# A change to a kernel

A Trainium2 kernel in raw Bass for eight cores. Each change is traced through the code before it is run; then its result is given, and at the end why.

## The inputs

From the reference program:

~~~python
D_MODEL = 1024
BATCH = 8
SEQ = 2048
DEPTH = 1
N_ATTN_HEADS = 8
HEAD_DIM = 64
D_ATTN = N_ATTN_HEADS * HEAD_DIM
D_POOL = D_MODEL - D_ATTN
POOL_WINDOWS = (2, 4, 8, 16)
N_POOL_GROUPS = len(POOL_WINDOWS)
POOL_GROUP_DIM = D_POOL // N_POOL_GROUPS
D_MIX = D_ATTN + D_POOL
D_IN_PROJ = 3 * D_ATTN + D_POOL
MOBA_BLOCK = 256
MOBA_TOPK = 3
Q_CHUNK = 128
ROPE_THETA = 10000.0
D_FF = ((8 * D_MODEL // 3 + 127) // 128) * 128
CONV_WIDTH = 3
RMS_EPS = 1e-6
NEG_INF = -1e30
kernel_name = "hybrid_moba_pool_convffn_layer"
def setup_inputs(seed: int = 0) -> dict:
    key = jax.random.key(seed)
    ks = jax.random.split(key, 16)
    f32 = jnp.float32
    def nrm(k, shape, scale):
        return jax.random.normal(k, shape, f32) * scale
    return {
        "x": nrm(ks[0], (BATCH, SEQ, D_MODEL), 1.0),
        "norm_mix_pre": 1.0 + nrm(ks[1], (DEPTH, D_MODEL), 0.05),
        "w_in": nrm(ks[2], (DEPTH, D_MODEL, D_IN_PROJ), D_MODEL ** -0.5),
        "w_pool": nrm(ks[3], (DEPTH, N_POOL_GROUPS, POOL_GROUP_DIM, POOL_GROUP_DIM), POOL_GROUP_DIM ** -0.5),
        "b_pool": nrm(ks[4], (DEPTH, D_POOL), 0.01),
        "pool_scale": 1.0 + nrm(ks[5], (DEPTH, D_POOL), 0.1),
        "w_out": nrm(ks[6], (DEPTH, D_MIX, D_MODEL), D_MIX ** -0.5),
        "norm_mix_post": 1.0 + nrm(ks[7], (DEPTH, D_MODEL), 0.05),
        "norm_ffn_pre": 1.0 + nrm(ks[8], (DEPTH, D_MODEL), 0.05),
        "w_up": nrm(ks[9], (DEPTH, D_MODEL, 2 * D_FF), D_MODEL ** -0.5),
        "conv_w": nrm(ks[10], (DEPTH, CONV_WIDTH, 1, 2 * D_FF), CONV_WIDTH ** -0.5),
        "conv_b": nrm(ks[11], (DEPTH, 2 * D_FF), 0.01),
        "w_down": nrm(ks[12], (DEPTH, D_FF, D_MODEL), D_FF ** -0.5),
        "norm_ffn_post": 1.0 + nrm(ks[13], (DEPTH, D_MODEL), 0.05),
    }
~~~

## The kernel

This version passes the check below. Parts that the changes do not touch are left out, as marked.

~~~python
import heapq
import numpy as np
from contextlib import ExitStack
import concourse.bass as bass
import concourse.mybir as mybir
from concourse.bass_utils import run_bass_kernel_spmd
from concourse.alu_op_type import AluOpType as ALU
F32 = mybir.dt.float32
BF16 = mybir.dt.bfloat16
AF = mybir.ActivationFunctionType
AX = mybir.AxisListType
S = 2048
D = 1024
NT = 16
NG = 4
H = 8
DH = 64
DFF = 2816
NPAIR = 22
NEG = -30000.0
EPS = 1e-6
SCALE = DH ** -0.5
COMPUTE = ("pe", "act", "dve", "pool")
P_ATT, P_PREP, P_SEC1, P_FFN = 0, 1000000, 2000000, 3000000
class Buf:
    def __init__(self, excl=False):
        self.w = []
        self.r = []
        self.pw = []
        self.excl = excl
    def rd(self):
        return self.w + self.r if self.excl else list(self.w)
    def wr_new(self):
        deps = self.r + self.w
        self.pw = deps
        self.w = []
        self.r = []
        return list(deps)
    def wr_more(self):
        return list(self.pw)
    def all(self):
        return self.r + self.w
class Sched:
    LAT = {("act", "pe"): 0.145, ("dve", "pe"): 0.145, ("pool", "pe"): 0.145, ("pe", "act"): 0.3, ("pe", "dve"): 0.272,
           ("act", "dve"): 0.102, ("act", "pool"): 0.15, ("dve", "act"): 0.093, ("dve", "pool"): 0.143,
           ("pool", "act"): 0.147, ("pool", "dve"): 0.102, ("act", "act"): 0.087, ("dve", "dve"): 0.104,
           ("pool", "pool"): 0.148}
    RATE = 300000.0
    CAST = 230000.0
    def __init__(self, nc, st):
        self.nc = nc
        self.st = st
        self.streams = {e: [] for e in COMPUTE + ("sp",)}
        self.sems = {e: st.enter_context(nc.semaphore("s_" + e)) for e in COMPUTE}
        self.dsem = {}
        self.order = 0
        self.base = 0
    def _collect(self, eng, rd, wr, wp, deps):
        ds = list(deps)
        for b in rd:
            ds += b.rd()
        for b in wr:
            ds += b.wr_new()
        for b in wp:
            ds += b.wr_more()
            if eng == "pe":
                ds += [h for h in b.w if h["eng"] == "pe"]
        return ds
    def _add(self, o, raw, rd, wr, wp, prio=None):
        seen = set()
        o["raw"] = [d for d in raw if id(d) not in seen and not seen.add(id(d))]
        o["idx"] = self.order
        o["prio"] = self.base + self.order if prio is None else prio
        self.order += 1
        self.streams[o["eng"]].append(o)
        for b in rd:
            b.r.append(o)
        for b in list(wr) + list(wp):
            b.w.append(o)
        return o
    @staticmethod
    def cost(eng, n, kind):
        if eng == "pe":
            return max(n, 60) / 2400.0 + 0.0025, n / 2400.0
        if eng == "act":
            occ = 0.051 + n / 1200.0
            if kind == "acc":
# ... lines 88 to 105 left out
        return 0.06, 0.06
    def op(self, eng, fn, rd=(), wr=(), wp=(), deps=(), n=512, kind=None):
        raw = self._collect(eng, rd, wr, wp, deps)
        occ, dur = self.cost(eng, n, kind)
        o = dict(fn=fn, kind="op", sig=False, seq=0, eng=eng, cost=occ, dur=dur)
        return self._add(o, raw, rd, wr, wp)
    def dma(self, queue, key, pairs, rd=(), wr=(), wp=(), deps=(), nbytes=524288, cast=False, prio=None):
        raw = self._collect(queue, rd, wr, wp, deps)
        if key not in self.dsem:
            self.dsem[key] = [self.st.enter_context(self.nc.semaphore("d_" + key)), 0]
        o = dict(kind="dma", key=key, sig=False, seq=0, eng=queue, ndma=len(pairs), nbytes=nbytes, cast=cast,
                 fn=lambda e: [e.dma_start(out=o_, in_=i_) for (o_, i_) in pairs],
                 cost=(0.62 if queue == "pool" else 0.45) * len(pairs))
        return self._add(o, raw, rd, wr, wp, prio)
    def schedule(self):
        ops = [o for s in self.streams.values() for o in s]
# ... lines 122 to 124 left out
        for o in ops:
            for d in o["raw"]:
                users[id(d)].append(o)
            remaining[id(o)] = len(o["raw"])
            ready[id(o)] = 0.0
# ... lines 130 to 138 left out
        for _ in range(len(ops)):
# ... lines 140 to 150 left out
            t, _, e = best
            while wait[e] and wait[e][0][0] <= t + 1e-9:
                c = heapq.heappop(wait[e])
                heapq.heappush(avail[e], c[1:])
# ... lines 155 to 162 left out
            self.est = max(self.est, fin)
            out[e].append(o)
            for u in users[id(o)]:
                if o["kind"] == "dma":
# ... lines 167 to 179 left out
    def emit(self, block):
        self.schedule()
        for e, s in self.streams.items():
            for o in s:
                best = {}
                o["deps"] = []
                for d in o["raw"]:
                    if d["kind"] == "dma":
                        o["deps"].append(d)
                    elif not (d["eng"] == "pe" and e == "pe"):
                        if d["eng"] not in best or best[d["eng"]]["pos"] < d["pos"]:
                            best[d["eng"]] = d
                for d in best.values():
                    d["sig"] = True
                    o["deps"].append(d)
        keyq = {}
        for e, s in self.streams.items():
# ... lines 197 to 228 left out
        block.gpsimd(make("pool"))
        block.scalar(make("act"))
        block.vector(make("dve"))
        block.tensor(make("pe"))
LAST = {}
def build():
    nc = bass.Bass("TRN2", target_bir_lowering=False)
    def din(name, shape):
        return nc.dram_tensor(name, list(shape), F32, kind="ExternalInput").ap()
# ... lines 238 to 254 left out
    out_d = nc.dram_tensor("out", [S, D], F32, kind="ExternalOutput").ap()
    x1_d = nc.dram_tensor("x1s", [S, D], F32, kind="Internal").ap()
    with ExitStack() as st:
        MEM = st.enter_context(nc.sbuf_tensor("MEM", [128, 53184], F32))
        top = [0]
        def carve(n):
            a = top[0]
            top[0] += n
            assert top[0] <= 53184, top[0]
            return a
        def f32v(a, n):
            return MEM[:, a:a + n]
        def b16v(a, n):
            return MEM[:, a:a + n].bitcast(BF16)
        aWIN, aKT, aQT, aVA, aHY = carve(8192), carve(8192), carve(4096), carve(6144), carve(8192)
        aXS, aXN, aRP, aST, aGP, aPL, aPT = carve(4096), carve(1024), carve(4096), carve(1536), carve(1024), carve(2816), carve(2048)
        wqk = [b16v(aWIN + i * 1024, 1024).rearrange("p (c n) -> p c n", c=8) for i in range(4)]
        wvu = [b16v(aWIN + 4096 + i * 2048, 2048).rearrange("p (c n) -> p c n", c=8) for i in range(2)]
# ... lines 273 to 276 left out
        KT = [b16v(aKT + i * 2048, 2048).rearrange("p (h n) -> p h n", h=8) for i in range(4)]
        wst = [f32v(a, 2048).rearrange("p (c n) -> p c n", c=8) for a in (aKT + 2048, aKT + 4096, aKT + 6144, aQT + 2048)]
        QT = [b16v(aQT + i * 2048, 2048).rearrange("p (h n) -> p h n", h=8) for i in range(2)]
        gbuf = [b16v(aQT + i * 512 if i < 4 else (aKT + (i - 4) * 512 if i < 20 else aQT + 2048 + (i - 20) * 512), 512)
                for i in range(NPAIR)]
        VA = b16v(aVA, 6144).rearrange("p (t r n) -> p t r n", t=NT, r=4)
        wd = [b16v(aVA + c * 512 if c < 12 else aWIN + (c - 12) * 512, 512) for c in range(NPAIR)]
        HY = b16v(aHY, 8192).rearrange("p (c n) -> p c n", c=8)
# ... lines 285 to 289 left out
        stg = [[b16v(aST + i * 512 + s * 256, 256) for s in range(2)] for i in range(3)]
        tden = [f32v(aGP + i * 512, 512) for i in range(2)]
        g_fpost = f32v(aGP, 1024)
        poolA = b16v(aPL, 768).rearrange("p (a g n) -> p a g n", a=3, g=4)
        wpool = b16v(aPL + 768, 256).rearrange("p (g n) -> p g n", g=4)
        uring = b16v(aPL + 1024, 1280).rearrange("p (t n) -> p t n", t=5)
        diffs = [b16v(aPL + 2304 + i * 256, 256) for i in range(2)]
        PT = [b16v(aPT + i * 256, 256) for i in range(4)]
# ... lines 298 to 316 left out
        MBT = MEM[0:64, aGM:aGM + 256].bitcast(BF16)
        aT8 = carve(256)
        top8 = f32v(aT8, 256).rearrange("p (a j) -> p a j", j=8)
        MB = b16v(carve(128), 128)
# ... lines 321 to 323 left out
        corr = f32v(aHL + 88, 88).rearrange("p (c k) -> p c k", c=44)
        PS = [st.enter_context(nc.psum_tensor("ps%d" % i, [128, 1024], F32)) for i in range(4)]
        bk = [PS[i // 2][:, (i % 2) * 512:(i % 2) * 512 + 512] for i in range(8)]
        bkh = [b.bitcast(BF16) for b in bk]
        bank = [Buf(excl=True) for _ in range(8)]
        block = st.enter_context(nc.Block())
        sc = Sched(nc, st)
        op, dma = sc.op, sc.dma
        B = {}
        def buf(name):
            if name not in B:
                B[name] = Buf()
            return B[name]
        def W(first, b):
            return dict(wr=[b]) if first else dict(wp=[b])
        sc.base = P_PREP
        dma("act", "c0", [(gcol, gcol_d)], wr=[buf("gcol")], nbytes=4096)
        dma("act", "c1", [(mk, mk_d), (colp, colp_d), (hm, hm_d)], wr=[buf("c1")], nbytes=60000)
        dma("pool", "cst", [(cst, idtri_d)], wr=[buf("cst")], nbytes=131072, cast=True)
        op("pool", lambda e: e.memset(mhalf, -0.5), wr=[buf("mhalf")], n=1, kind="set")
        op("dve", lambda e: e.memset(MEM[64:72, aQT:aQT + 2048], 0.0), wr=[buf("QTm0")], n=1950)
        ones = float(np.array([0x3F803F80], np.uint32).view(np.float32)[0])
        def va_ones(half, deps=()):
            op("dve", lambda e: e.memset(MEM[:, aVA + 3072 * half:aVA + 3072 * half + 3072].rearrange(
                "p (a n) -> p a n", n=96)[:, :, 32:64], ones), wr=[buf("VAones%d" % half)], deps=deps, n=1024)
        va_ones(0)
        op("dve", lambda e: e.memset(kmD, 0.0), wr=[buf("kmD")], n=128)
        def load_x(tt, deps=()):
            s = tt % 4
            dma("sp", "fx%d" % s, [(xs[s], x_d[tt * 128:(tt + 1) * 128, :])], wr=[buf("xs%d" % s)], deps=deps)
        def load_rope(G, deps=()):
            s = G % 2
            dma("sp", "rp%d" % s, [(rpt[s], rope_d[G])], wr=[buf("rp%d" % s)], deps=deps)
        xsrc = {}
        for tt in range(NT):
            xsrc[tt] = (xs[tt % 4], buf("xs%d" % (tt % 4)))
        for i in range(3):
            xsrc[4 + i] = (f32v(aVA + 3072 + 1024 * i, 1024), buf("x%d" % (4 + i)))
        def first_x(tt):
            return dma("sp", "xf%d" % tt, [(xsrc[tt][0], x_d[tt * 128:(tt + 1) * 128, :])], wr=[xsrc[tt][1]])
        WCH = [("qk", i) for i in range(4)] + [("vu", i) for i in range(4)]
        def load_w(n):
            kind, i = WCH[n]
            src = w_qk_d[i] if kind == "qk" else w_vu_d[i]
            dma("sp", "ws%d" % (n % 4), [(wst[n % 4], src)], wr=[buf("ws%d" % (n % 4))], nbytes=1048576)
        def cast_w(n):
            kind, i = WCH[n]
            st_, sb = wst[n % 4], buf("ws%d" % (n % 4))
            for c in range(8):
                dst = wqk[i][:, c, :] if kind == "qk" else wvu[i // 2][:, c, (i % 2) * 256:(i % 2) * 256 + 256]
                db = buf("wqk%d" % i) if kind == "qk" else buf("wvu%d" % (i // 2))
                first = c == 0 and (kind == "qk" or i % 2 == 0)
                if c % 2 == 0:
                    op("dve", lambda e, c=c, dst=dst: e.tensor_scalar(out=dst, in0=st_[:, c, :], scalar1=gcol[:, c:c + 1],
                                                                      scalar2=None, op0=ALU.mult),
                       rd=[sb, buf("gcol")], n=300, kind="x2", **W(first, db))
                else:
                    op("act", lambda e, c=c, dst=dst: e.activation(out=dst, in_=st_[:, c, :], func=AF.Copy,
                                                                   scale=gcol[:, c:c + 1]),
                       rd=[sb, buf("gcol")], n=256, kind="sb", **W(first, db))
        for tt in range(4):
            first_x(tt)
        load_w(0)
        dma("sp", "rp0", [(rpt[0], rope_d[0])], wr=[buf("rp0")])
        for n in range(1, 4):
            load_w(n)
        for tt in range(4, 7):
            first_x(tt)
        dma("sp", "rp1", [(rpt[1], rope_d[1])], wr=[buf("rp1")])
        dma("pool", "c2", [(poolA, poolA_d), (wpool, w_pool_d.rearrange("g i o -> i g o"))], wr=[buf("poolc")],
            nbytes=1048576, cast=True)
        def rsqrt(i, tt):
            v, y, s = rv[i][:, tt:tt + 1], rs[i][:, tt:tt + 1], sq[i][:, tt:tt + 1]
            op("pool", lambda e: e.tensor_scalar(out=v, in0=s, scalar1=1.0 / D, scalar2=EPS, op0=ALU.mult, op1=ALU.add),
               rd=[buf("sq%d_%d" % (i, tt))], wr=[buf("rv%d_%d" % (i, tt))], kind="one")
            op("pool", lambda e: e.tensor_tensor(out=y, in0=v, in1=mhalf, op=ALU.pow),
               rd=[buf("rv%d_%d" % (i, tt)), buf("mhalf")], wr=[buf("rs%d_%d" % (i, tt))], kind="pow")
            return buf("rs%d_%d" % (i, tt))
        hT_b = [buf("hT%d" % t) for t in range(NT)]
        yT_b = [buf("yT%d" % g) for g in range(NG)]
        hT2_b = [buf("hT2_%d" % t) for t in range(NT)]
        VA_b = [buf("VA%d" % t) for t in range(NT)]
        class Ring:
            def __init__(self, ids):
                self.ids = ids
                self.n = 0
            def get(self):
                i = self.ids[self.n % len(self.ids)]
                self.n += 1
                return i
        ring = Ring(list(range(8)))
        nstg = [0]
        def prep_norm(tt, evac):
            xa, xab = xsrc[tt]
            xb = buf("xn%d" % (tt % 2))
            op("act", lambda e: e.activation(out=xn[tt % 2], in_=xa, func=AF.Square, accum_out=sq[0][:, tt:tt + 1]),
               rd=[xab], wr=[xb, buf("sq0_%d" % tt)], n=1024, kind="acc")
            rb = rsqrt(0, tt)
            op("dve", lambda e: e.tensor_scalar(out=xn[tt % 2], in0=xa, scalar1=rs[0][:, tt:tt + 1], scalar2=None, op0=ALU.mult),
               rd=[xab, rb], wr=[xb], n=1024, kind="x2")
            transposes(tt, xb, hT_b[tt], evac, ring.get())
        def transposes(tt, xb, dst_b, evac, b):
            for c in range(8):
                op("pe", lambda e, c=c: e.transpose(out=bkh[b][:, c * 128:(c + 1) * 128],
                                                    in_=xn[tt % 2][:, c * 128:(c + 1) * 128], identity=ident),
                   rd=[xb, buf("cst")], n=128, **W(c == 0, bank[b]))
            op(evac, lambda e: (e.copy if evac == "act" else e.tensor_copy)(
                out=HY[:, :, tt * 128:(tt + 1) * 128], in_=bkh[b].rearrange("p (c n) -> p c n", c=8)),
               rd=[bank[b]], wr=[dst_b], n=1024, kind=None if evac == "act" else "x2")
        def qk_unit(G, kind, hg):
            wi = (0 if kind == "k" else 2) + hg
            bb = [ring.get(), ring.get()]
            for s in range(2):
                for c in range(8):
                    op("pe", lambda e, c=c, s=s: e.matmul(bk[bb[s]], lhsT=wqk[wi][:, c, s * 128:(s + 1) * 128],
                                                          rhs=HY[:, c, G * 512:(G + 1) * 512], start=(c == 0), stop=(c == 7)),
                       rd=[buf("wqk%d" % wi)] + hT_b[4 * G:4 * G + 4], **W(c == 0, bank[bb[s]]))
            rb = buf("rp%d" % (G % 2))
            t_b = [buf("rt%d" % i) for i in range(4)]
            for i, (s, a) in enumerate(((0, 0), (0, 1), (1, 1), (1, 0))):
                op("dve", lambda e, i=i, s=s, a=a: e.tensor_tensor(out=rtmp[i], in0=bk[bb[s]], in1=rpt[G % 2][:, a, :],
                                                                  op=ALU.mult),
                   rd=[bank[bb[s]], rb], wr=[t_b[i]])
            k_ = nstg[0] % 3
            nstg[0] += 1
            sb_ = [buf("stg%d_%d" % (k_, s)) for s in range(2)]
            op("pool", lambda e: e.tensor_tensor(out=stg[k_][0], in0=rtmp[0], in1=rtmp[2], op=ALU.subtract),
               rd=[t_b[0], t_b[2]], wr=[sb_[0]])
            op("pool", lambda e: e.tensor_tensor(out=stg[k_][1], in0=rtmp[3], in1=rtmp[1], op=ALU.add),
               rd=[t_b[1], t_b[3]], wr=[sb_[1]])
            if kind == "k":
                dst, db = KT[G], buf("KT%d_%d" % (G, hg))
                alias = buf("ws%d" % (G - 1)).all() if G else []
            else:
                dst, db = QT[G % 2], buf("QT%d_%d" % (G % 2, hg))
                alias = buf("ws3").all() if G == 1 else []
            for s in range(2):
                dma("pool" if G == 0 else "sp", "sg%d%d_%d" % (G == 0, k_, s), [(dst[32 * s:32 * s + 32, 4 * hg:4 * hg + 4, :], stg[k_][s])],
                    rd=[sb_[s]], deps=alias, nbytes=131072, **W(s == 0, db))
            if kind == "k":
                for s in range(2):
                    op("dve", lambda e, s=s: e.tensor_reduce(out=ksum[:, s, :], in_=stg[k_][s].rearrange("p (j n) -> p j n", j=2),
                                                             axis=AX.X, op=ALU.add),
                       rd=[sb_[s]], wr=[buf("ksum%d" % s)])
                    op("dve", lambda e, s=s: e.tensor_tensor(
                        out=kmD[:, hg, s, :, 2 * G:2 * G + 2], in0=ksum[:, s, :].unsqueeze(1).to_broadcast([128, 4, 2]),
                        in1=hm.unsqueeze(2).to_broadcast([128, 4, 2]), op=ALU.mult),
                       rd=[buf("ksum%d" % s), buf("c1")], wp=[buf("kmD")], n=8)
            return k_
        def gating(G, ks):
            b = ring.get()
            g_v = bk[b][:, 0:256]
            first = [True]
            for i in range(4):
                for hg in range(2):
                    for s in range(2):
                        op("pe", lambda e, i=i, hg=hg, s=s: e.matmul(
                            g_v[:, i * 64 + hg * 32:i * 64 + hg * 32 + 32], lhsT=stg[ks[hg]][s][:, i * 128:(i + 1) * 128],
                            rhs=kmD[:, hg, s, :, :].rearrange("p h j -> p (h j)"), start=(s == 0), stop=(s == 1)),
                           rd=[buf("stg%d_%d" % (ks[hg], s)), buf("kmD")], n=64, **W(first[0], bank[b]))
                        first[0] = False
            def tab(a):
                return mk[:, a, 2 * G:2 * G + 2, :].unsqueeze(2).to_broadcast([128, 2, 16, 8])
            def v4(ap):
                return ap.rearrange("p (q r j) -> p q r j", q=2, r=16)
            gmb, tpb = buf("gm"), buf("top8")
            op("dve", lambda e: e.tensor_tensor(out=v4(gm), in0=v4(g_v), in1=tab(0), op=ALU.add),
               rd=[bank[b], buf("c1")], wr=[gmb], n=256)
            for r in range(32):
                op("dve", lambda e, r=r: e.max(out=top8[:, r, :], in_=gm[:, r * 8:(r + 1) * 8]),
                   rd=[gmb], n=8, **W(r == 0, tpb))
            gm3 = gm.rearrange("p (a j) -> p a j", j=8)
            op("dve", lambda e: e.tensor_tensor(out=gm3, in0=gm3, in1=top8[:, :, 2:3].to_broadcast([128, 32, 8]), op=ALU.is_ge),
               rd=[tpb], wr=[gmb], n=256)
            op("dve", lambda e: e.tensor_tensor(out=v4(gm), in0=v4(gm), in1=tab(1), op=ALU.mult), rd=[buf("c1")], wr=[gmb], n=256)
            for q in range(2):
                op("dve", lambda e, q=q: e.tensor_tensor(
                    out=MB[:, q * 128:(q + 1) * 128].rearrange("p (i j h) -> p i h j", i=2, h=8),
                    in0=gm[:, q * 128:(q + 1) * 128].rearrange("p (i h j) -> p i h j", i=2, h=8),
                    in1=mk[:, 2, 2 * G + q, :].unsqueeze(1).unsqueeze(1).to_broadcast([128, 2, 8, 8]), op=ALU.add),
                   rd=[gmb, buf("c1")], n=128, **W(q == 0, buf("MB")))
            mT = bkh[b][0:64, 512:1024]
            for i in range(4):
                op("pe", lambda e, i=i: e.transpose(out=mT[:, i * 128:(i + 1) * 128], in_=MB[:, i * 64:(i + 1) * 64],
                                                    identity=ident),
                   rd=[buf("MB"), buf("cst")], n=128, **W(i == 0, bank[b]))
            op("dve", lambda e: e.tensor_copy(out=MBT, in_=mT), rd=[bank[b]], wr=[gmb])
            dma("sp", "mbt", [(QT[G % 2][64:72, :, :], MBT)], rd=[gmb],
                wr=[buf("QTm%d" % (G % 2))], nbytes=60000)
        def vu1(tt, s):
            b = ring.get()
            for c in range(8):
                op("pe", lambda e, c=c: e.matmul(bk[b], lhsT=HY[:, c, tt * 128:(tt + 1) * 128], rhs=wvu[s][:, c, :],
                                                 start=(c == 0), stop=(c == 7)),
                   rd=[buf("wvu%d" % s), hT_b[tt]], **W(c == 0, bank[b]))
            if s == 0:
                for r in range(2):
                    op("act", lambda e, r=r: e.copy(
                        out=VA[:, tt, :, 128 * r:128 * r + 64],
                        in_=bk[b].rearrange("p (r two n) -> p r two n", two=2, n=64)[:, :, r, :]),
                       rd=[bank[b]], n=256, **W(r == 0, VA_b[tt]))
            else:
                op("act", lambda e: e.copy(out=uring[:, tt % 5, :], in_=bk[b]), rd=[bank[b]], wr=[buf("ur%d" % (tt % 5))])
        def pool_mix(G):
            yT_b[G].r = sum([hT_b[4 * G + i].all() for i in range(4)], [])
            for g in range(4):
                b = [ring.get(), ring.get()]
                for i in range(4):
                    tt = 4 * G + i
                    op("pe", lambda e, g=g, i=i, tt=tt, b=b: e.matmul(
                        bk[b[0]][:, i * 128:(i + 1) * 128], lhsT=uring[:, tt % 5, g * 128:(g + 1) * 128],
                        rhs=poolA[:, 2 if tt == 0 else 0, g, :], start=True, stop=(tt == 0)),
                       rd=[buf("ur%d" % (tt % 5)), buf("poolc")], n=128, **W(i == 0, bank[b[0]]))
                    if tt > 0:
                        op("pe", lambda e, g=g, i=i, tt=tt, b=b: e.matmul(
                            bk[b[0]][:, i * 128:(i + 1) * 128], lhsT=uring[:, (tt - 1) % 5, g * 128:(g + 1) * 128],
                            rhs=poolA[:, 1, g, :], start=False, stop=True),
                           rd=[buf("ur%d" % ((tt - 1) % 5)), buf("poolc")], wp=[bank[b[0]]], n=128)
                df = diffs[g % 2]
                op("act", lambda e, df=df, b=b: e.copy(out=df, in_=bk[b[0]]), rd=[bank[b[0]]], wr=[buf("df%d" % (g % 2))])
                op("pe", lambda e, g=g, df=df, b=b: e.matmul(bk[b[1]], lhsT=wpool[:, g, :], rhs=df, start=True, stop=True),
                   rd=[buf("df%d" % (g % 2)), buf("poolc")], wr=[bank[b[1]]])
                op("dve", lambda e, g=g, b=b: e.tensor_scalar(
                    out=HY[:, 4 + g, G * 512:(G + 1) * 512], in0=bk[b[1]], scalar1=colp[:, g:g + 1],
                    scalar2=colp[:, 4 + g:5 + g], op0=ALU.add, op1=ALU.mult),
                   rd=[bank[b[1]], buf("c1")], **W(g == 0, yT_b[G]))
        def attn(G):
            nkt = 4 * G + 4
            its = [(h, kt) for h in range(H) for kt in range(nkt)]
            N = len(its)
            def qk(n):
                h, kt = its[n]
                nd = kt - 4 * G
                c0 = max(0, nd) * 128
                b = n % 2
                op("pe", lambda e: e.matmul(bk[b][:, c0:512], lhsT=KT[kt // 4][0:72, h, (kt % 4) * 128:(kt % 4) * 128 + 128],
                                            rhs=QT[G % 2][0:72, h, c0:512], start=True, stop=(nd < 0)),
                   rd=[buf("KT%d_%d" % (kt // 4, h // 4)), buf("QT%d_%d" % (G % 2, h // 4)), buf("QTm%d" % (G % 2)),
                       buf("KTind%d" % (kt // 4))], wr=[bank[b]], n=512 - c0)
                if nd >= 0:
                    op("pe", lambda e: e.matmul(bk[b][:, c0:c0 + 128], lhsT=ident, rhs=tri, start=False, stop=True),
                       rd=[buf("cst")], wp=[bank[b]], n=128)
            qk(0)
            qk(1)
            for n in range(N):
                h, kt = its[n]
                c0 = max(0, kt - 4 * G) * 128
                b, p = n % 2, n % 4
                pb = 2 + h % 2
                op("act", lambda e, c0=c0, b=b, p=p: e.activation(out=PT[p][:, c0:512], in_=bk[b][:, c0:512], func=AF.Exp,
                                                                  scale=SCALE),
                   rd=[bank[b]], wr=[buf("PT%d" % p)], n=512 - c0)
                op("pe", lambda e, h=h, kt=kt, c0=c0, p=p, pb=pb: e.matmul(
                    bk[pb][:, c0:512], lhsT=VA[:, kt, h // 2, 64 * (h % 2):64 * (h % 2) + 128], rhs=PT[p][:, c0:512],
                    start=(kt == 0), stop=(kt == nkt - 1)),
                   rd=[buf("PT%d" % p), VA_b[kt], buf("VAones%d" % (kt // 8))], n=512 - c0, **W(kt == 0, bank[pb]))
                if n + 2 < N:
                    qk(n + 2)
                if kt == nkt - 1:
                    r = h % 2
                    v0, d0 = 64 * r, 64 * (1 - r)
                    tb, rcb, rib = buf("tden%d" % r), buf("rec%d" % r), buf("rinv%d" % r)
                    op("dve", lambda e, pb=pb, r=r, d0=d0: e.transpose(out=tden[r][d0:d0 + 64, :], in_=bk[pb][d0:d0 + 64, :]),
                       rd=[bank[pb]], wr=[tb])
                    op("dve", lambda e, r=r, v0=v0, d0=d0: e.reciprocal(
                        out=rec[v0:v0 + 64, r, :], in_=tden[r][d0:d0 + 64, :].rearrange("p (b k) -> p b k", k=32)[:, :, 0]),
                       rd=[tb], wr=[rcb], n=16, kind="x8")
                    op("dve", lambda e, r=r, v0=v0: e.transpose(
                        out=rinv[r][v0:v0 + 64, :], in_=rec[v0:v0 + 64, r, :].unsqueeze(2).to_broadcast([64, 16, 32])),
                       rd=[rcb], wr=[rib])
                    op("dve", lambda e, h=h, pb=pb, r=r, v0=v0: e.tensor_tensor(
                        out=HY[v0:v0 + 64, h // 2, G * 512:(G + 1) * 512], in0=bk[pb][v0:v0 + 64, :],
                        in1=rinv[r][v0:v0 + 64, :], op=ALU.mult),
                       rd=[bank[pb], rib], wp=[yT_b[G]])
        x1w = [None] * NT
        bulk = []
        def pair_rd(p):
            return [bank[2 * p], bank[2 * p + 1]]
        def sec1(tt):
            G, s, p = tt // 4, tt % 4, 2 + tt % 2
            load_x(tt)
            for dh in range(2):
                for c in range(8):
                    op("pe", lambda e, c=c, dh=dh: e.matmul(
                        PS[p][:, dh * 512:(dh + 1) * 512], lhsT=HY[:, c, tt * 128:(tt + 1) * 128],
                        rhs=w_out_sb[:, c, dh * 512:(dh + 1) * 512], start=(c == 0), stop=(c == 7)),
                       rd=[yT_b[G], buf("w_out%d" % dh)], **W(c == 0, bank[2 * p + dh]))
            xb, nb, xsb = buf("xn%d" % (tt % 2)), buf("n1a%d" % (tt % 2)), buf("xs%d" % s)
            op("act", lambda e: e.activation(out=xn[tt % 2], in_=PS[p][:, :], func=AF.Square, accum_out=sq[1][:, tt:tt + 1]),
               rd=pair_rd(p), wr=[xb, buf("sq1_%d" % tt)], n=1024, kind="acc")
            rb = rsqrt(1, tt)
# ... lines 615 to 619 left out
            x1w[tt] = dma("sp", "x1w%d" % s, [(x1_d[tt * 128:(tt + 1) * 128, :], xs[s])], rd=[xsb])
            op("act", lambda e: e.activation(out=xn[tt % 2], in_=xs[s], func=AF.Square, accum_out=sq[2][:, tt:tt + 1]),
               rd=[xsb], wr=[xb, buf("sq2_%d" % tt)], n=1024, kind="acc")
            rb2 = rsqrt(2, tt)
# ... lines 624 to 631 left out
        def load_wu(n):
            s = n % 4
            dma("pool", "wu%d" % s, [(wu[s], w_up_d[n % NPAIR])], wr=[buf("wu%d" % s)], deps=wu_alias[s] if n < 4 else (),
                nbytes=1048576, cast=True)
        def up_section(g, pairs, alias_tA, alias_g):
            prev = [None]
            halo_al = union(["c1"])
            for p in range(NPAIR):
                n = g * NPAIR + p
                ws = n % 4
                for half in range(2):
# ... lines 643 to 646 left out
                    for c in range(8):
                        for tb in range(2):
                            op("pe", lambda e, c=c, half=half, pr=pr, ws=ws, tb=tb: e.matmul(
# ... lines 650 to 652 left out
                               rd=[buf("wu%d" % ws)] + hT2_b[8 * g + 4 * tb:8 * g + 4 * tb + 4],
                               **W(c == 0, bank[2 * pr + tb]))
                    pb = pair_rd(pr)
                    op("act", lambda e, pr=pr, ch=ch, ts=ts: e.activation(
                        out=tA[ts], in_=PS[pr][:, :], func=AF.Identity, scale=cwb[:, ch, 2:3], bias=cwb[:, ch, 3:4]),
                       rd=pb + [buf("cwb")], wr=[tA_b[ts]], deps=alias_tA if u < 4 else (), n=1024, kind="ptr")
# ... lines 659 to 673 left out
                if g == 0:
                    load_wd(p, buf("wu%d" % ws).pw[-1:])
                def fin(n=n, p=p):
                    tg, tv = (2 * n) % 4, (2 * n + 1) % 4
                    op("act", lambda e: e.activation(out=tA[tg], in_=tA[tg], func=AF.Silu), rd=[tA_b[tg]], wr=[tA_b[tg]],
                       n=1024, kind="sb")
                    op("pool", lambda e: e.tensor_tensor(out=gbuf[p], in0=tA[tg], in1=tA[tv], op=ALU.mult),
                       rd=[tA_b[tg], tA_b[tv]], wr=[g_b[p]], deps=alias_g(p) if g == 0 else (), n=1024)
                if prev[0] is not None:
                    prev[0]()
                prev[0] = fin
            prev[0]()
        outs = []
        def down(g):
            for i in range(8):
                tt = 8 * g + i
                p, s = i % 4, tt % 4
                xsb = buf("xs%d" % s)
                dma("sp", "x%d" % s, [(xs[s], x1_d[tt * 128:(tt + 1) * 128, :])], wr=[xsb], deps=[x1w[tt]])
                order = [(dh, c) for c in range(NPAIR) for dh in range(2)] if i == 0 else \
                    [(dh, c) for dh in range(2) for c in range(NPAIR)]
                for dh, c in order:
                    op("pe", lambda e, c=c, dh=dh, i=i, p=p: e.matmul(
                        bk[2 * p + dh], lhsT=gbuf[c][:, i * 128:(i + 1) * 128], rhs=wd[c][:, dh * 512:(dh + 1) * 512],
                        start=(c == 0), stop=(c == NPAIR - 1)),
                       rd=[g_b[c], buf("wd%d" % c)], **W(c == 0, bank[2 * p + dh]))
                nb = buf("n1b%d" % (tt % 2))
                op("act", lambda e, p=p, tt=tt: e.activation(out=n1b[tt % 2], in_=PS[p][:, :], func=AF.Square,
                                                             accum_out=sq[0][:, tt:tt + 1]),
                   rd=pair_rd(p), wr=[nb, buf("sq0_%d" % tt)], deps=n1_alias, n=1024, kind="acc")
                rb = rsqrt(0, tt)
                op("dve", lambda e, p=p, tt=tt: e.scalar_tensor_tensor(
                    out=n1b[tt % 2], in0=PS[p][:, :], scalar=rs[0][:, tt:tt + 1], in1=g_fpost, op0=ALU.mult, op1=ALU.mult),
                   rd=pair_rd(p) + [rb, buf("g3")], wr=[nb], n=1024)
                op("dve", lambda e, tt=tt, s=s: e.tensor_tensor(out=xs[s], in0=n1b[tt % 2], in1=xs[s], op=ALU.add),
                   rd=[nb], wr=[xsb], n=1024)
                outs.append(dma("sp", "o%d" % s, [(out_d[tt * 128:(tt + 1) * 128, :], xs[s])], rd=[xsb]))
        def union(names):
            return sum([buf(n).all() for n in names], [])
        def prep(G):
            sc.base = P_PREP
            for tt in range(4 * G, 4 * G + 4):
                prep_norm(tt, "act" if tt < 8 and tt % 2 else "dve")
            if G == 0:
                first_x(7)
                for n in range(4):
                    cast_w(n)
                    load_w(n + 4)
                bulk.append(buf("ws3").w[-1])
            for g in ([0] if G == 0 else [1, 2, 3] if G == 1 else []):
                dma("pool", "blk%d" % g, [(KT[g][64:72, :, :], blk_d[:, g * 512:(g + 1) * 512].unsqueeze(1).to_broadcast([8, H, 512]))],
                    wr=[buf("KTind%d" % g)], deps=buf("ws%d" % (g - 1)).all() if g else [], nbytes=65536, cast=True)
            if G == 1:
                op("dve", lambda e: e.memset(MEM[64:72, aQT + 2048:aQT + 4096], 0.0), wr=[buf("QTm1")], deps=buf("ws3").all(), n=1950)
            if G == 1:
                xal = sum([xsrc[i][1].all() for i in (4, 5, 6)], [])
                for t in range(8, NT):
                    VA_b[t].r = list(xal)
                va_ones(1, xal)
            ks = []
            for kind, hg in (("k", 0), ("k", 1), ("q", 0), ("q", 1)):
                k_ = qk_unit(G, kind, hg)
                if kind == "q":
                    ks.append(k_)
            if G >= 2:
                gating(G, ks)
            for s in range(2):
                if G == 0:
                    cast_w(4 + 2 * s)
                    cast_w(5 + 2 * s)
                if G == 1 and s == 1:
                    pool_mix(0)
                for tt in range(4 * G, 4 * G + 4):
                    vu1(tt, s)
            if 1 <= G < 3:
                for tt in range(4 * G + 4, 4 * G + 8):
                    load_x(tt, bulk)
                load_rope(G + 1, bulk)
            if G > 0:
                pool_mix(G)
        prep(0)
        ring = Ring([4, 5, 6, 7])
        sc.base = P_ATT
        attn(0)
        prep(1)
        sc.base = P_ATT
        attn(1)
        prep(2)
        prep(3)
        sc.base = P_SEC1
        w_al = union(["wvu0", "wvu1"])
        w_out_v = w_out_d.rearrange("(c p) n -> p c n", p=128)
        for i in range(2):
            dma("pool", "wout%d" % i, [(w_out_sb[:, :, i * 512:(i + 1) * 512], w_out_v[:, :, i * 512:(i + 1) * 512])],
                wr=[buf("w_out%d" % i)], deps=union(["wqk%d" % i for i in range(4)]), nbytes=2097152, cast=True)
        dma("sp", "g12", [(g_post, gains_d[0]), (g_fpre, gains_d[1])], wr=[buf("g12")], deps=w_al, nbytes=1048576)
        dma("sp", "cwb", [(cwb, cwb_d)], wr=[buf("cwb")], deps=union(["top8"]), nbytes=90000)
        for i in range(2):
            buf("n1a%d" % i).r = list(w_al)
        sc.base = P_ATT
        attn(2)
        sc.base = P_SEC1
        for tt in range(8):
            sec1(tt)
        sc.base = P_ATT
        attn(3)
        dma("sp", "g3", [(g_fpost, gains_d[2])], wr=[buf("g3")], deps=union(["tden0", "tden1"]))
        wu_alias[0] = union(["poolc"])
        wu_alias[1] = union(["ur%d" % i for i in range(5)])
        pt_al = union(["PT%d" % i for i in range(4)] + ["rinv0", "rinv1"])
        wu_alias[2] = wu_alias[3] = pt_al
        sc.base = P_SEC1
        for tt in range(8, 16):
            sec1(tt)
        sc.base = P_FFN
        for n in range(4):
            load_wu(n)
        va_al = union(["VA%d" % t for t in range(NT)] + ["VAones0", "VAones1"])
        wo_al = union(["w_out0", "w_out1", "g12"])
        w_down_v = w_down_d.rearrange("(c p) n -> p c n", p=128)
        rp_al = union(["rp0", "rp1"] + ["rt%d" % i for i in range(4)])
        q_al = [union(["QT%d_0" % s, "QT%d_1" % s, "QTm%d" % s]) for s in range(2)]
        k_al = union(["KT%d_%d" % (g, h) for g in range(NG) for h in range(2)] + ["KTind%d" % g for g in range(NG)])
        def alias_g(p):
            return q_al[0] if p < 4 else (k_al if p < 20 else q_al[1])
        def pairs(u):
            return u % 2 if u < 10 else (u - 10) % 4
        def load_wd(c, dep=()):
            dma("pool", "wd%d" % c, [(wd[c], w_down_v[:, c, :])], wr=[buf("wd%d" % c)],
                deps=(va_al if c < 12 else wo_al) + list(dep), cast=True)
        n1_alias = ()
        for i in range(2):
            buf("n1b%d" % i).r = buf("n1a%d" % i).all()
        up_section(0, pairs, rp_al, alias_g)
        hb, cb_ = buf("halo"), buf("corr")
        op("pool", lambda e: e.tensor_tensor(out=corr[:, :, 0], in0=halo[:, :, 1], in1=cwb[:, :, 1], op=ALU.mult),
           rd=[hb, buf("cwb")], wr=[cb_], n=44)
        op("pool", lambda e: e.tensor_tensor(out=corr[:, :, 1], in0=halo[:, :, 1], in1=cwb[:, :, 0], op=ALU.mult),
           rd=[hb, buf("cwb")], wp=[cb_], n=44)
        op("pool", lambda e: e.tensor_tensor(out=halo[:, :, 0], in0=halo[:, :, 0], in1=cwb[:, :, 0], op=ALU.mult),
           rd=[buf("cwb")], wr=[hb], n=44)
# ... lines 815 to 819 left out
        op("sp", lambda e: e.nop(), deps=outs)
        sc.emit(block)
        LAST["sched"] = sc
    return nc
def host_prep(inputs):
# ... lines 825 to 827 left out
    w_qk = np.empty((4, 128, 8, 256), f)
    for i, (off, hg) in enumerate(((512, 0), (512, 1), (0, 0), (0, 1))):
        for s in range(2):
            for h in range(4):
                a = off + (4 * hg + h) * 64 + 32 * s
                w_qk[i, :, :, s * 128 + h:s * 128 + 128:4] = wi4[:, :, a:a + 32].transpose(1, 0, 2)
    w_vu = np.stack([wi4[:, :, 1024 + 256 * i:1280 + 256 * i].transpose(1, 0, 2) for i in range(4)])
# ... lines 835 to 881 left out
_NC_CACHE = {}
def kernel(**inputs):
    shared = host_prep(inputs)
    x = np.asarray(inputs["x"], np.float32)
    if "nc" not in _NC_CACHE:
        _NC_CACHE["nc"] = build()
    nc = _NC_CACHE["nc"]
    in_maps = [dict(shared, x=np.ascontiguousarray(x[b])) for b in range(8)]
    res = run_bass_kernel_spmd(nc, in_maps, core_ids=list(range(8)))
    return np.stack([r["out"] for r in res.results], axis=0).astype(np.float32)
~~~

## The check

Each version is built for the chip and then run in the instruction-level simulator with its race detector on. The run must end, and the outputs must be finite and agree with the reference within bounds. A version can fail by a data race, a semaphore race, a deadlock, NaN or inf, wrong values, a read of memory that it has not written, or a refusal by the build. The simulator fills memory that was never written with NaN and refuses most reads of bytes that still belong to an earlier tile.

## Change 1, to the kernel above

~~~diff
--- before.py
+++ after.py
@@ -359,9 +359,10 @@
             xsrc[tt] = (xs[tt % 4], buf("xs%d" % (tt % 4)))
         for i in range(3):
             xsrc[4 + i] = (f32v(aVA + 3072 + 1024 * i, 1024), buf("x%d" % (4 + i)))
+        xsrc[7] = (f32v(aGP, 1024), buf("x7"))
         def first_x(tt):
             return dma("sp", "xf%d" % tt, [(xsrc[tt][0], x_d[tt * 128:(tt + 1) * 128, :])], wr=[xsrc[tt][1]])
-        WCH = [("qk", i) for i in range(4)] + [("vu", i) for i in range(4)]
+        WCH = [("qk", i) for i in (0, 2, 1, 3)] + [("vu", i) for i in range(4)]
         def load_w(n):
             kind, i = WCH[n]
             src = w_qk_d[i] if kind == "qk" else w_vu_d[i]
@@ -387,7 +388,7 @@
         dma("sp", "rp0", [(rpt[0], rope_d[0])], wr=[buf("rp0")])
         for n in range(1, 4):
             load_w(n)
-        for tt in range(4, 7):
+        for tt in range(4, 8):
             first_x(tt)
         dma("sp", "rp1", [(rpt[1], rope_d[1])], wr=[buf("rp1")])
         dma("pool", "c2", [(poolA, poolA_d), (wpool, w_pool_d.rearrange("g i o -> i g o"))], wr=[buf("poolc")],
@@ -710,52 +711,65 @@
                 outs.append(dma("sp", "o%d" % s, [(out_d[tt * 128:(tt + 1) * 128, :], xs[s])], rd=[xsb]))
         def union(names):
             return sum([buf(n).all() for n in names], [])
-        def prep(G):
+        def norms(G):
             sc.base = P_PREP
             for tt in range(4 * G, 4 * G + 4):
-                prep_norm(tt, "act" if tt < 8 and tt % 2 else "dve")
-            if G == 0:
-                first_x(7)
-                for n in range(4):
-                    cast_w(n)
-                    load_w(n + 4)
-                bulk.append(buf("ws3").w[-1])
+                prep_norm(tt, "act" if tt < 4 and tt % 2 else "dve")
+        def qk_all(G):
             for g in ([0] if G == 0 else [1, 2, 3] if G == 1 else []):
                 dma("pool", "blk%d" % g, [(KT[g][64:72, :, :], blk_d[:, g * 512:(g + 1) * 512].unsqueeze(1).to_broadcast([8, H, 512]))],
                     wr=[buf("KTind%d" % g)], deps=buf("ws%d" % (g - 1)).all() if g else [], nbytes=65536, cast=True)
             if G == 1:
                 op("dve", lambda e: e.memset(MEM[64:72, aQT + 2048:aQT + 4096], 0.0), wr=[buf("QTm1")], deps=buf("ws3").all(), n=1950)
-            if G == 1:
-                xal = sum([xsrc[i][1].all() for i in (4, 5, 6)], [])
-                for t in range(8, NT):
-                    VA_b[t].r = list(xal)
-                va_ones(1, xal)
             ks = []
-            for kind, hg in (("k", 0), ("k", 1), ("q", 0), ("q", 1)):
+            for kind, hg in (("k", 0), ("q", 0), ("k", 1), ("q", 1)):
                 k_ = qk_unit(G, kind, hg)
                 if kind == "q":
                     ks.append(k_)
-            if G >= 2:
-                gating(G, ks)
-            for s in range(2):
-                if G == 0:
-                    cast_w(4 + 2 * s)
-                    cast_w(5 + 2 * s)
-                if G == 1 and s == 1:
-                    pool_mix(0)
-                for tt in range(4 * G, 4 * G + 4):
-                    vu1(tt, s)
-            if 1 <= G < 3:
-                for tt in range(4 * G + 4, 4 * G + 8):
-                    load_x(tt, bulk)
-                load_rope(G + 1, bulk)
-            if G > 0:
-                pool_mix(G)
-        prep(0)
+            return ks
+        def next_x(G):
+            for tt in range(4 * G, 4 * G + 4):
+                load_x(tt, bulk)
+            load_rope(G, bulk)
+        def vu(G, s):
+            for tt in range(4 * G, 4 * G + 4):
+                vu1(tt, s)
+        def prep(G):
+            norms(G)
+            ks = qk_all(G)
+            gating(G, ks)
+            vu(G, 0)
+            vu(G, 1)
+            if G < 3:
+                next_x(G + 1)
+            pool_mix(G)
+        norms(0)
+        for n in range(4):
+            cast_w(n)
+            load_w(n + 4)
+        bulk.append(buf("ws3").w[-1])
+        qk_all(0)
+        norms(1)
+        for n in range(4, 8):
+            cast_w(n)
+        xal = sum([xsrc[i][1].all() for i in (4, 5, 6)], [])
+        for t in range(8, NT):
+            VA_b[t].r = list(xal)
+        for i in range(2):
+            buf("tden%d" % i).r = xsrc[7][1].all()
+        va_ones(1, xal)
         ring = Ring([4, 5, 6, 7])
+        qk_all(1)
+        vu(0, 0)
         sc.base = P_ATT
         attn(0)
-        prep(1)
+        sc.base = P_PREP
+        vu(1, 0)
+        vu(0, 1)
+        pool_mix(0)
+        vu(1, 1)
+        next_x(2)
+        pool_mix(1)
         sc.base = P_ATT
         attn(1)
         prep(2)
~~~

### Trace

1. Diff in order.
- Hunk 1: `xsrc[7] = (f32v(aGP, 1024), buf("x7"))` moves the source of token tile 7 from `xs[3]` to the tden area. `WCH` becomes qk 0, 2, 1, 3, then vu 0..3.
- Hunk 2: `first_x` runs for tiles 4..7 before rp1.
- Hunk 3: `prep` splits into `norms`, `qk_all`, `next_x`, `vu`. Units run k0, q0, k1, q1. Evacuation on ACT happens only for odd tiles below 4.
- Top level: the order is norms(0), casts 0..3, qk_all(0), norms(1), casts 4..7, `va_ones(1)`, Ring [4..7], qk_all(1), vu(0,0), attn(0), vu(1,0), vu(0,1), pool_mix(0), vu(1,1), next_x(2), pool_mix(1), attn(1).

2. x7 in aGP. `tden = [f32v(aGP + i * 512, 512)...]` covers the same 1024 words. The DMA writes under x7, and the Square and the scale in `prep_norm(7)` read it. After norms(1), `buf("tden%d" % i).r = xsrc[7][1].all()` puts the DMA and both readers into each tden buffer; `all()` builds a fresh list each time. The first `e.transpose(out=tden[r]...)` uses `wr=[tb]`, so `wr_new` returns them. `g3` depends on tden0 and tden1. No overlap in time remains.

3. Weight order. n=0: w_qk 0 into wst[0]; n=1: w_qk 2 into wst[1]; n=2: w_qk 1; n=3: w_qk 3. `cast_w(n)` takes the same `i` from `WCH[n]` and writes `wqk[i]` under `wqk%d`. `qk_unit` reads `wi = (0 if kind == "k" else 2) + hg`, so q0 reads wqk[2]. Names and bytes match. `load_w(n + 4)` is traced after `cast_w(n)` and takes its readers. The vu chunks keep slots 0..3, and `bulk` takes load 7.

4. Staging ring of 3. G=0 uses slots 0,1,2,0; G=1 uses 1,2,0,1; G=2 uses 2,0,1,2; G=3 uses 0,1,2,0. Does `gating` read a recycled q0? At G=2, q0 is in slot 0 and q1 in slot 2, with k1 in slot 1; at G=3 they are 1 and 0, with k1 in 2. Both q slots are still live. Keys `sg1..` go only to pool and `sg0..` only to sp, so no key changes queue.

5. Staging aliases. KT[1] lies on wst[0] and QT[1] on wst[3]. `alias = buf("ws%d" % (G - 1)).all()` in qk_all(1) is evaluated after casts 4..7, so the last readers are included. The blk1..3 DMAs and the QTm1 memset are traced at that point as well. For G=0, KT[0] and QT[0] touch no wst.

6. VA upper half. x4..x6 occupy aVA+3072 onward. `xal` is formed after norms(1), and `va_ones(1, xal)` and `VA_b[t].r` for t from 8 carry it. vu(0,0) and vu(1,0) write tiles 0..7, the lower half. This closes by the deps.

7. uring. vu(0,1) writes slots 0..3 and pool_mix(0) reads them. vu(1,1) then writes 4,0,1,2 with `wr`, after those reads. pool_mix(1) reads slot 3 for tile 3 and then 4,0,1,2. The content order is sound. For xs and rope, next_x(2) follows norms(0) and qk_all(0) and uses `wr`, so the old readers are waited for.

8. HY holds hT first and y later. Who reads hT columns 0..511 after attn(0) starts to write there? The attn write is `out=HY[v0:v0 + 64, h // 2, G * 512:(G + 1) * 512]` with `wp=[yT_b[G]]`. For G=0 that is chunks 0..3, columns 0..511. The reader is `vu1(tt, 1)` for tt 0..3: `lhsT=HY[:, c, tt * 128:(tt + 1) * 128]`, c from 0 to 7, `rd=[buf("wvu1"), hT_b[tt]]`. Chunks 0..3 are the same bytes.

9. Is anything between them? `wp` uses `wr_more()`, which returns `pw`. `yT_b[0].pw` is empty at attn(0), because `yT_b[G].r = sum(...)` stands in `pool_mix(0)`, traced later. So the attn write does not wait for hT readers. In the other direction, `vu1` collects `hT_b[tt].w`, only the transpose evacuation; attn writes are recorded in `yT_b[0].w`. Neither side names the other.

10. Could the TensorE order save it? Before the change vu1(0..3, 1) was traced ahead of attn(0). Now vu(0,1) is traced after attn(0) and after vu(1,0), with base 1000000 plus order against base 0 for attn. The choosing lines in `schedule` are left out, yet its heap is keyed by prio. vu(0,1) can precede head 0 only if its matmuls are ready and the PE idle. It needs wvu1, the last weights cast (chunks 6 and 7), and stands behind vu(1,0) in priority.

11. First trips of attn(0). Head 0 has kt 0..3; after the fourth PV matmul VectorE transposes, takes the reciprocal and writes HY[0:64, 0, 0:512]. Head 1 writes HY[64:128, 0, 0:512], head 2 HY[0:64, 1, ...]. The last, head 7, writes HY[64:128, 3, ...]. TensorE gets only bank waits: head 2's first PV matmul on bank 2 waits for head 0's reader of that bank. A vu1(0,1) matmul placed between head 0's last PV matmul and head 2's first has no order against head 0's VectorE write. Heads 6 and 7 have no later PE wait in attn(0) at all; bank 2 and 3 are next taken by attn(1).

12. Where the PE has already waited on that VectorE write, the read is ordered but takes y in place of h. That gives wrong u in pool_mix, finite. The 32 matmuls of vu(0,1) take about 7 µs of PE time, while eight head writes are spread over the attention, so a placement that is ordered against all eight looks unlikely. A placement wholly before head 0's last PV matmul would be harmless, but vu(1,0) and the attention matmuls outrank it.

13. Does G=1 share the hole? vu(1,0), vu(1,1) and pool_mix(1) are traced before attn(1), and pool_mix(1) sets `r` and calls `wr_new`, so `pw` then holds the hT readers. Groups 2 and 3 do the same. Only group 0 is exposed.

14. Weighing. The aGP reuse, weight order, staging and VA aliases close by their deps. The fault is HY columns 0..511, chunks 0..3: attn(0) writes and vu(0,1) reads with no dependency either way. The forecast is that the race detector meets an unordered pair first; wrong pooled values are the second candidate, if every read happens to be ordered after the writes.

Verdict before the run: it fails with a data race (chance of passing: 5 in 100).

### Result

The version failed with a data race.

~~~text
RaceCondition: Single-core race (core 0)
READ(MEM) without proper synchronization with prior op WRITE(MEM) which is DVE instruction #117, but this READ is only synchronized with DVE instructions through #113.
Prior Instruction I-2974 : DVE TensorTensor out=[dt.bfloat16@MEM_set+6862848:[[106368, 64], [1, 512]]] in=[dt.float32@ps1_set+66048:[[1024, 64], [1, 512]], dt.float32@MEM_set+3454720:[[53184, 64], [1, 512]]] op=AluOpType.mult  update:S[s_dve]++1
Current Instruction I-4715 :  PE Matmult out=[dt.float32@ps2_set:[[1024, 128], [1, 512]]] in=[dt.bfloat16@MEM_set+12800:[[106368, 128], [1, 512]], dt.bfloat16@MEM_set+55296:[[106368, 128], [1, 128]]] start_tensor_calc=False stop_tensor_calc=False tile_size=(128, 128) tile_position=(0, 0) 
~~~

## Trying a fix

Steps 8 and 9 found it. DVE #117 writes at 6862848 = 64 * 106368 + 55296: partition 64, chunk 1, so head 3. The PE reads 55296, tile 0, c=1 of `vu(0, 1)`, synchronized only through #113. The readers must be traced first and seed `yT_b[0].pw`.

~~~diff
--- before.py
+++ after.py
@@ -762,9 +762,10 @@
         qk_all(1)
         vu(0, 0)
+        vu(0, 1)
+        yT_b[0].pw = sum([hT_b[i].all() for i in range(4)], [])
         sc.base = P_ATT
         attn(0)
         sc.base = P_PREP
         vu(1, 0)
-        vu(0, 1)
         pool_mix(0)
         vu(1, 1)
~~~

Every `hT_b[0..3]` reader now exists before attn(0), and `wr_more()` hands them to each head write. Moving `vu(0, 1)` alone would leave the order to priorities. The new waits point only at earlier-traced work, so no cycle arises. uring slots 0..3 are still written before pool_mix(0), and vu(1,1) still follows. The remaining risk is a second race hidden by the first, or something in the left-out part of `schedule`. Chance of passing: 85 in 100.

The patched version passed the check.

The race detector reported no race in that run; the version was not run on a chip. This cures the fault: the hT reads precede all writes of `attn(0)`. Given up is `vu(0, 1)`'s place behind `attn(0)` and `vu(1, 0)`, with its overlap with the head writes. Neither the move nor the `pw` line was run alone. By step 13 the printed code leaves no other group open to this fault.

## Why change 1 failed

The rule is in `Sched._collect`: dependencies exist only through Bufs and explicit `deps` lists, never through addresses. Before the change, `pw` was empty too; the eight-bank ring gave `vu1(0..3, 1)` banks 0..3, which `attn(0)` had to wait for. Tile 3 against head 0's write also leaned on the schedule. A chip would be harmed: engines synchronise only by semaphores, and even an ordered late read takes y for h (not run).

The trace in hindsight. The forecast of a data race was right. Step 9 decided it, and step 11 foresaw the form of the message: the bank waits reach only an earlier head. Steps 10 and 12 leaned on the left-out `schedule`; the message settles that `vu1(0, 1)` did land among attn's heads. The patched version passed with the aGP, weight-order, staging and VA changes in place, which supports steps 2 to 6 in the simulator only. Step 14's second candidate, y read for h, is removed by the move and the `pw` line together.

To carry over. When a call is moved past another that overwrites the same bytes under a different Buf name, look for the dependency list that joins the two names at that point of the trace, and check whether something else, such as the reuse of PSUM banks here, had been supplying the order before.
